# A change to a kernel

A Trainium2 kernel in raw Bass. Each change is traced through the code before it is run; then its result is given, and at the end why.

## The inputs

From the reference program:

~~~python
D_MODEL = 1024
BATCH = 1
SEQ = 1024
DEPTH = 1
DEC_BATCH = 8
DEC_SEQ = 16
PAST_LEN = 256
CHUNK = 64
QBLOCK = 128
HEAD_DIM = 64
N_HEADS = D_MODEL // HEAD_DIM
GROUP_HEADS = N_HEADS // 4
SB_HEADS = GROUP_HEADS
SWA_HEADS = GROUP_HEADS
SWA_KV_HEADS = max(1, SWA_HEADS // 2)
SWA_GROUP = SWA_HEADS // SWA_KV_HEADS
WINDOW = 128
DIFF_HEADS = GROUP_HEADS
DIFF_QK_DIM = HEAD_DIM // 2
FOX_HEADS = GROUP_HEADS
D_FF = 4 * D_MODEL
PLE_DIM = 256
NUM_BUCKETS = 32
MAX_DISTANCE = 128
T5_HEADS = SWA_HEADS + DIFF_HEADS
RMS_EPS = 1e-6
NEG_INF = -1e30
IN_WIDTHS = ((SB_HEADS * HEAD_DIM,) * 3
             + (SWA_HEADS * HEAD_DIM, SWA_KV_HEADS * HEAD_DIM, SWA_KV_HEADS * HEAD_DIM)
             + (DIFF_HEADS * HEAD_DIM,) * 3
             + (FOX_HEADS * HEAD_DIM,) * 3
             + (FOX_HEADS,))
D_IN = sum(IN_WIDTHS)
kernel_name = "hybrid_streaming_encoder_step"
_drawn_inputs = setup_inputs
def setup_inputs(seed: int = 0) -> dict:
    key = jax.random.key(seed)
    ks = jax.random.split(key, 26)
    nrm = lambda k, shape, sc: jax.random.normal(k, shape, jnp.float32) * sc
    wk = min(WINDOW, PAST_LEN)
    return {
        "x_prompt": nrm(ks[0], (BATCH, SEQ, D_MODEL), 1.0),
        "x_sample": nrm(ks[1], (DEC_BATCH, DEC_SEQ, D_MODEL), 1.0),
        "cache_a_kv": nrm(ks[2], (DEPTH, DEC_BATCH, PAST_LEN, 2, SB_HEADS, HEAD_DIM), 1.0),
        "cache_b_kv": nrm(ks[3], (DEPTH, DEC_BATCH, wk, 2, SWA_KV_HEADS, HEAD_DIM), 1.0),
        "cache_c_kv": nrm(ks[4], (DEPTH, DEC_BATCH, PAST_LEN, 2, DIFF_HEADS, HEAD_DIM), 1.0),
        "cache_d_kv": nrm(ks[5], (DEPTH, DEC_BATCH, PAST_LEN, 2, FOX_HEADS, HEAD_DIM), 1.0),
        "cache_d_logf": jax.nn.log_sigmoid(2.0 + nrm(ks[6], (DEPTH, DEC_BATCH, PAST_LEN, FOX_HEADS), 0.5)),
        "p_prompt": nrm(ks[7], (DEPTH, BATCH, SEQ, PLE_DIM), 1.0),
        "p_sample": nrm(ks[8], (DEPTH, DEC_BATCH, DEC_SEQ, PLE_DIM), 1.0),
        "g_attn": 1.0 + nrm(ks[9], (DEPTH, D_MODEL), 0.05),
        "w_in": nrm(ks[10], (DEPTH, D_MODEL, D_IN), D_MODEL ** -0.5),
        "b_f": 2.0 + nrm(ks[11], (DEPTH, FOX_HEADS), 0.1),
        "swa_sinks": nrm(ks[12], (DEPTH, SWA_HEADS), 0.5),
        "lam_q": nrm(ks[13], (DEPTH, 2, DIFF_QK_DIM), 0.1),
        "lam_k": nrm(ks[14], (DEPTH, 2, DIFF_QK_DIM), 0.1),
        "diff_gain": 1.0 + nrm(ks[15], (DEPTH, HEAD_DIM), 0.05),
        "rel_bias": nrm(ks[16], (NUM_BUCKETS, T5_HEADS), 0.1),
        "w_out": nrm(ks[17], (DEPTH, D_MODEL, D_MODEL), D_MODEL ** -0.5),
        "g_mlp": 1.0 + nrm(ks[18], (DEPTH, D_MODEL), 0.05),
        "w_up": nrm(ks[19], (DEPTH, D_MODEL, D_FF), D_MODEL ** -0.5),
        "w_down": nrm(ks[20], (DEPTH, D_FF, D_MODEL), D_FF ** -0.5),
        "w_ple_gate": nrm(ks[21], (DEPTH, D_MODEL, D_MODEL), D_MODEL ** -0.5),
        "w_ple_proj": nrm(ks[22], (DEPTH, PLE_DIM, D_MODEL), PLE_DIM ** -0.5),
        "g_final": 1.0 + nrm(ks[23], (D_MODEL,), 0.05),
    }
def setup_inputs(seed=0):
    import zlib
    import numpy as np
    out = dict(_drawn_inputs(seed))
    spreads = {}
    factors = {'cache_d_logf': 6.569, 'swa_sinks': 8.0, 'lam_q': 3.683, 'lam_k': 6.49, 'diff_gain': 3.221}
    for name, (base, spread) in spreads.items():
        noise = np.random.default_rng([zlib.crc32(name.encode()), seed]).standard_normal(out[name].shape)
        drawn = base * np.exp(spread * noise) if base else spread * noise
        out[name] = __import__('jax').numpy.asarray(drawn.astype(out[name].dtype))
    for name, factor in factors.items():
        out[name] = (out[name] * factor).astype(out[name].dtype)
    return out
~~~

## The kernel

This version passes the check below. Parts that the changes do not touch are left out, as marked.

~~~python
from contextlib import ExitStack
import concourse.bass as bass
from concourse import mybir
F32 = mybir.dt.float32
F32R = mybir.dt.float32r
ALU = mybir.AluOpType
ACT = mybir.ActivationFunctionType
AX = mybir.AxisListType
P = 128
D = 1024
SEQ = 1024
DEC_B, DEC_S, PAST = 8, 16, 256
TILES = (SEQ + DEC_B * DEC_S) // P
SAMPLE = TILES - 1
KD = D // P
HD = 64
# ... lines 17 to 27 left out
BAND = 384
# ... lines 29 to 35 left out
GROUPS = "ABCD"
DF_COL = 2816
def encoder(nc, i, o):
    with ExitStack() as ctx:
        def sem(name):
            return ctx.enter_context(nc.semaphore(name))
        proj = nc.dram_tensor("proj_rows", (TILES * P, D_IN), F32).ap()
        heads = nc.dram_tensor("head_rows", (TILES * P, D), F32).ap()
        toep = nc.dram_tensor("bias_rows", (8, P * BAND), F32).ap()
# ... lines 45 to 52 left out
        w_in = [sem(f"w_loaded{r}") for r in range(RAW)]
        w_hi = sem("w_hi_done")
        w_lo = sem("w_lo_done")
        c_in = sem("const_in")
        def w_load(sp, s, r, src, first=False):
            if not first:
                sp.wait_ge(w_lo, s - RAW + 1)
            sp.dma_start(wraw[:, r, 0:src.shape[-1]], src).then_inc(w_in[r], 16)
# ... lines 61 to 72 left out
        def rows(ap_p, ap_s, t):
            return ap_p[t * P:(t + 1) * P, :] if t < SAMPLE else ap_s
        with ExitStack() as mem:
# ... lines 76 to 82 left out
            t_in, t_wide, t_mm, t_row, t_out = (sem(n) for n in ("tab_in", "tab_wide", "tab_mm", "tab_row", "tab_out"))
            with nc.Block() as block:
                @block.sync
                def _(sp):
# ... lines 87 to 95 left out
                def _(dve):
                    dve.wait_ge(t_in, 32)
                    nc.vector.tensor_copy(tabw[:, :, :], tab[:, :].unsqueeze(2).broadcast_to((32, 8, P))).then_inc(t_wide, 1)
# ... lines 99 to 102 left out
                def _(pe):
# ... lines 104 to 107 left out
        turn_full = sem("turn_full")
        x_hi, x_lo = sem("x_hi"), sem("x_lo")
        def turn(n, src, TP, half):
            if n:
                nc.tensor.wait_ge(x_lo, 2 * (n - 1) + half + 1)
            for k in range(4):
                last = nc.tensor.transpose(TP[half][:, k * P:(k + 1) * P], src[:, (4 * half + k) * P:(4 * half + k + 1) * P], ident)
# ... lines 115 to 128 left out
        with ExitStack() as mem:
# ... lines 130 to 144 left out
            g_in = sem("g_in")
            xr_in = [sem("x_rows_in0"), sem("x_rows_in1")]
            sq, ms_d, rm_d, rs_d, xn_d = sem("x_squared"), sem("x_mean"), sem("x_root"), sem("x_rstd"), sem("x_normed_done")
            mm_full, ev_d = sem("proj_mm_full"), sem("proj_evacuated")
            st = [sem(f"proj_stored{x}") for x in range(3)]
# ... lines 150 to 165 left out
            z_in, z_v, z_a, z_pe, z_out = (sem(n) for n in ("gate_in_sem", "gate_dve", "gate_act", "gate_pe", "gate_out"))
            with nc.Block() as block:
                @block.sync
                def _(sp):
                    def load_rows(t):
                        if t >= 2:
                            sp.wait_ge(xn_d, t - 1)
                        sp.dma_start(xr[:, t % 2, :], rows(i["x_prompt"], i["x_sample"], t)).then_inc(xr_in[t % 2], 16)
# ... lines 174 to 192 left out
                    sp.dma_start(o["d_logf_prompt"].rearrange("(t p) h -> p t h", p=P), gl[:, 0:SAMPLE, :]).then_inc(z_out, 16)
                    sp.dma_start(o["d_logf_sample"], gl[:, SAMPLE, :]).then_inc(z_out, 16)
# ... lines 195 to 201 left out
                def _(pool):
# ... lines 203 to 213 left out
                def _(act):
# ... lines 215 to 258 left out
                def _(dve):
                    def scale(t):
                        dve.wait_ge(sq, t + 1)
                        nc.vector.tensor_scalar(ms[:, t:t + 1], ss[:, t:t + 1], 1.0 / D, EPS, ALU.mult, ALU.add).then_inc(ms_d, 1)
# ... lines 263 to 265 left out
                        nc.vector.scalar_tensor_tensor(xn[:, t % 2, :], xr[:, t % 2, :], rs[:, t:t + 1], gB[:, :],
                                                       ALU.mult, ALU.mult).then_inc(xn_d, 1)
# ... lines 268 to 287 left out
                    nc.vector.tensor_tensor(gx[:, :, :], gx[:, :, :], bf[:, :].unsqueeze(1).broadcast_to((P, TILES, 4)), ALU.add).then_inc(z_v, 1)
# ... lines 289 to 292 left out
                    nc.vector.tensor_tensor(new[:, :, :], masks[:, C_BK4:C_END].rearrange("p (b h) -> p b h", b=DEC_B),
                                            gl[:, SAMPLE, :].unsqueeze(1).broadcast_to((P, DEC_B, 4)), ALU.mult).then_inc(z_v, 1)
# ... lines 295 to 299 left out
                    for n, (src, dst) in enumerate(((fp, fps), (fs, fss))):
                        dve.wait_ge(z_v, 6)
                        nc.vector.tensor_tensor_scan(dst[:, :], src[:, :], src[:, :], 0.0, ALU.add, ALU.min).then_inc(z_v, 1)
                    dve.wait_ge(z_v, 8)
                    nc.vector.tensor_tensor(fsb[:, :].rearrange("p (b n) -> p b n", b=DEC_B),
                                            fss[:, PAST:PAST + DEC_S].unsqueeze(1).broadcast_to((32, DEC_B, DEC_S)),
                                            masks[0:32, C_QB:C_QB + P].rearrange("p (b n) -> p b n", b=DEC_B), ALU.mult).then_inc(z_v, 1)
# ... lines 307 to 309 left out
                def _(pe):
                    def gate_rows():
                        pe.wait_ge(z_in, 80)
                        pe.wait_ge(z_v, 3)
                        for t in range(SAMPLE):
# ... lines 315 to 320 left out
                    def gate_columns():
                        pe.wait_ge(z_v, 8)
                        for t in range(SAMPLE):
                            nc.tensor.transpose(pc[:, 4 * t:4 * t + 4], fps[:, t * P:(t + 1) * P], ident[0:4, 0:4])
                        pe.wait_ge(z_v, 9)
                        nc.tensor.matmul(pc[:, 4 * SAMPLE:4 * TILES], fsb[:, :], masks[0:32, C_QH:C_QH + 4], start=True, stop=True).then_inc(z_pe, 1)
# ... lines 327 to 357 left out
        with ExitStack() as mem:
# ... lines 359 to 361 left out
            TW = 4
            msk = sb("att_masks", [P, C_END])
            qr, kr = (sb(f"{n}_rows", [P, TILES, HD]) for n in "qk")
            kc = sb("k_cache_rows", [P, 16, HD])
            vr, vc = sb("v_rows", [P, 2, TILES, HD]), sb("v_cache_rows", [P, 2, 16, HD])
            tw = sb("rows_twice", [P, TW, 4, 2 * HD])
# ... lines 368 to 380 left out
            ot = sb("out_turned", [HD, P])
            ob = sb("head_out", [P, 2, TILES, HD])
            osq = sb("out_squared", [P, TILES, HD])
            st_ = sb("stats", [P, 64])
            lq, lk, lp = (sb(f"lam_rows_{n}", [P, 64]) for n in "qkp")
            lam = sb("lam", [P, 4])
            dg = sb("diff_gain_rows", [P, HD])
            S = [mem.enter_context(nc.psum_tensor(f"scores{x}", [P, W], F32)) for x in range(2)]
            TB = [mem.enter_context(nc.psum_tensor(f"turns{x}", [P, 512], F32)) for x in range(3)]
# ... lines 390 to 396 stand in the diff
                "read0": "bank 0 is evacuated", "read1": "bank 1", "read2": "bank 2",
                "s_full": "PE: a unit's scores are in PSUM",
                "a_abs": "A: |z|", "a_exp": "A: exp(-|z|)", "a_ln": "A: ln(1 + exp(-|z|))",
                "a_sp": "A: softplus(z)", "a_sum": "A: summed from the newest key back",
                "a_logw": "A: log weights, the scores have been read", "a_ready": "A: weights can be transposed",
                "b_max": "B: negated row maximum without the sink", "m_ready": "B, C, D: a unit's negated row maximum",
                "e_ready": "B, C, D: a unit's exponentials, its scores have been read",
# ... lines 404 to 410 stand in the diff
                "ot_read": "it is in SBUF", "o_full": "PE: a tile's output is in PSUM", "o_read": "it is in SBUF",
                "o_sum": "B: row sum with the sink", "o_recip": "B, C, D: 1 / row sum",
                "n_sq": "C: squared outputs", "n_sum": "C: their sums", "n_mean": "C: mean squares", "n_ln": "C: their logs",
                "n_rstd": "C: 1 / rms", "n_scaled": "C: outputs scaled by it", "n_done": "C: the head's output is normed",
                "bias_near": "B, C: a head's near bias with its mask", "bias_ready": "B, C: a head's bias tiles",
                "stored0": "an even head's output is stored", "stored1": "an odd head's",
            }
            q = {name: sem("att_" + name) for name in NAMES}
            JOBS = [(g, e) for g in GROUPS for e in range(2)]
            NT = TILES * len(JOBS)
            def group(i):
                return JOBS[i // TILES][0]
            def odd(i):
                return JOBS[i // TILES][1]
            def is_sample(i):
                return i % TILES == SAMPLE
# ... lines 427 to 430 left out
            def keys(i):
# ... lines 432 to 435 left out
            def blocks(i):
                return cached(group(i)) + 1 if is_sample(i) else keys(i) // P
            def first_block(i):
                return i % TILES - keys(i) // P + 1
            UNITS = [(i, m) for i in range(NT) for m in range(2 if group(i) == "C" else 1)]
            UNIT = {u: n for n, u in enumerate(UNITS)}
            def tiles_before(i, groups):
                return sum(group(x) in groups for x in range(i))
            def units_before(u, groups):
                return sum(group(x) in groups for x, _ in UNITS[:u])
            def prep_chunks(job):
                c = cached(JOBS[job][0])
                return [("prep", job, "k", 0), ("prep", job, "k", 4), ("prep", job, "q", 0), ("prep", job, "q", 4), ("prep", job, "m", 0)] + \
                    [("prep", job, "c", x) for x in range(0, DEC_B * c, 4)]
            ORDER, AFTER = prep_chunks(0), {}
            for i_ in range(NT):
                ORDER += [("tile", i_, b) for b in range(0, blocks(i_), 4)]
                AFTER[i_] = []
                nxt, t_ = i_ // TILES + 1, i_ % TILES
                if nxt < len(JOBS) and t_ <= 4:
                    AFTER[i_] = prep_chunks(nxt)[2 * t_:2 * (t_ + 1)]
                ORDER += AFTER[i_]
            WHERE = {c: n for n, c in enumerate(ORDER)}
            PREP = {c: k for k, c in enumerate(c for c in ORDER if c[0] == "prep")}
            PREP_LIST, PREPS = list(PREP), len(PREP)
            def loads(g):
                return {"A": 2, "B": 12, "C": 12, "D": 4 + DEC_B}[g]
            per = {"rows_in": 16 * 3 * len(JOBS), "job_in0": 16 * sum(map(loads, GROUPS)), "turned": len(ORDER), "s_full": len(UNITS),
                   "b_max": 2 * TILES, "m_ready": len(UNITS) - 2 * TILES, "e_ready": len(UNITS) - 2 * TILES,
                   "bd_ready": len(JOBS), "ot_full": len(JOBS), "ot_read": len(JOBS), "o_full": NT, "o_read": NT,
                   "o_sum": 2 * TILES, "b_sink": 2 * TILES, "o_recip": 6 * TILES, "prep_hi": PREPS, "twice": PREPS,
                   "f_gates": 2, "f_ready": 2, "f_scores": 2 * SAMPLE, "bias_near": 4, "bias_ready": 4,
# ... lines 468 to 474 left out
            def at(name, k):
                return (NT if name == "o_full" else 1) + per[name] * turn_of["j"] + k
# ... lines 477 to 483 left out
            def wait_tile_turned(eng, i):
                last = WHERE[("tile", i, 4 * ((blocks(i) - 1) // 4))] + 1 if i >= 0 else 0
                eng.wait_ge(q["turned"], at("turned", last))
# ... lines 487 to 502 left out
            def job_loaded(eng, job):
                e = JOBS[job][1]
                eng.wait_ge(q[f"job_in{e}"], at(f"job_in{e}", 16 * sum(loads(JOBS[x][0]) for x in range(e, job + 1, 2))))
            def evacuate_tile(eng, copy, i):
                for b in range(0, blocks(i), 4):
                    n = WHERE[("tile", i, b)]
                    k = min(4, blocks(i) - b) * P
                    eng.wait_ge(q["turned"], at("turned", n + 1))
                    eng.wait_ge(q["o_full"], at("o_full", max(i - 1, 0)))
                    copy(pt[i % 2][:, b * P:b * P + k], TB[n % 3][:, 0:k]).then_inc(q[f"read{n % 3}"], 1)
            def scale(g):
                return 32 ** -0.5 if g == "C" else HD ** -0.5
            def low_rows(g):
                return (slice(32, 64), slice(96, 128)) if g == "C" else (slice(HD, 2 * HD),)
# ... lines 517 to 520 left out
            def new_keys(ks_part, job):
                c = cached(JOBS[job][0])
                return ks_part[:, JOBS[job][1], :, P * c:P * c + DEC_S]
            def past_keys(ks_part, job, x):
                c = cached(JOBS[job][0])
                return ks_part[:, JOBS[job][1], x // c:x // c + 4 // c, 0:P * c]
            with nc.Block() as block:
                @block.sync
                def _(sp):
# ... lines 530 to 534 left out
                    def body(j):
                        for job, (g, e) in enumerate(JOBS):
# ... lines 537 to 542 left out
                            def rows_of(col, hh):
                                return proj[:, bass.ds(col + HD * hh, HD)].rearrange("(t p) d -> p t d", p=P)
                            def cache_of(col):
                                return cache[:, bass.ds(col + HD * kvh, HD)].rearrange("(s p) d -> p s d", p=P)
                            sp.wait_ge(q["twice"], at("twice", PREP[prep_chunks(job - 1)[-1]] + 1 if job else 0))
                            sp.dma_start(kr[:, :, :], rows_of(K_COL[g], kvh)).then_inc(q["rows_in"], 16)
                            sp.dma_start(qr[:, :, :], rows_of(Q_COL[g], h)).then_inc(q["rows_in"], 16)
                            sp.dma_start(kc[:, 0:nb, :], cache_of(0)).then_inc(q["rows_in"], 16)
# ... lines 551 to 553 left out
                            if g in "BC":
                                hb = h + (4 if g == "C" else 0)
                                src = toep[bass.ds(hb, 1), 127:127 + P * (BAND - 1)].rearrange("o (p c) -> (o p) c", p=P)
                                sp.dma_start(bi[:, e, :], src[:, 0:2 * P]).then_inc(done, 16)
                                src = toep[bass.ds(hb, 1), 127:127 + DEC_S * (BAND - 1)].rearrange("o (p c) -> (o p) c", p=DEC_S)
                                for b in range(DEC_B):
                                    sp.dma_start(bs[b * DEC_S:(b + 1) * DEC_S, e, 0:P + DEC_S], src[:, 0:P + DEC_S]).then_inc(done, 16)
                                src = i["rel_bias"][15, bass.ds(hb, 1)] if g == "C" else i["swa_sinks"][bass.ds(h, 1)]
                                sp.dma_start(hs[:, e:e + 1], src.partition_broadcast(P)).then_inc(done, 16)
# ... lines 563 to 570 left out
                def _(pool):
                    for name in NAMES:
                        pool.sem_inc(q[name], NT if name == "o_full" else 1)
                    pool.sem_inc(primed_sem, 1)
                    pool.wait_ge(a_in, 64)
                    def copies(j):
                        half, new = SEQ // 2, P // 2
                        for g, col in (("a", 256), ("c", 1536), ("d", 2304)):
                            yield o[f"{g}_kv_prompt"][bass.ds(j * half, half), :], proj[bass.ds(j * half, half), col:col + 512]
                            yield o[f"{g}_kv_sample"][bass.ds(j * new, new), :], proj[bass.ds(j * new + SEQ, new), col:col + 512]
                        yield o["b_kv_prompt"][bass.ds(j * new, new), :], proj[bass.ds(j * new + SEQ - P, new), 1024:1280]
                        seqs = DEC_B // 2
# ... lines 583 to 588 stand in the diff
                        wait_weights(pool, s)
                        nc.gpsimd.tensor_tensor(bd[:, :].rearrange("p (b n) -> p b n", b=DEC_B),
                                                probs(s)[:, n - DEC_S:n].unsqueeze(1).broadcast_to((P, DEC_B, DEC_S)),
                                                msk[:, C_BK:C_BK + P].rearrange("p (b n) -> p b n", b=DEC_B),
                                                ALU.mult).then_inc(q["bd_ready"], 1)
                    def norm(job):
                        e = JOBS[job][1]
                        x = ob[:, e, :, :]
                        pool.wait_ge(q["o_read"], at("o_read", TILES * (job + 1)))
                        nc.gpsimd.tensor_tensor(osq[:, :, :], x, x, ALU.mult).then_inc(q["n_sq"], 1)
                        pool.wait_ge(q["n_rstd"], at("n_rstd", e + 1))
                        nc.gpsimd.tensor_tensor(x, x, st_[:, 52:52 + TILES].unsqueeze(2).broadcast_to((P, TILES, HD)), ALU.mult).then_inc(q["n_scaled"], 1)
                        pool.wait_ge(q["n_scaled"], at("n_scaled", e + 1))
# ... lines 602 to 613 stand in the diff
                def _(act):
                    nc.scalar.preload_act_table_set("natural_log_exp_and_others")
                    act.wait_ge(a_set, 3)
                    nc.scalar.activation(lam[:, 2:4], lam[:, 0:2], ACT.Exp).then_inc(a_set, 1)
                    act.wait_ge(primed_sem, 1)
                    def prep(chunk):
                        _, job, what, x = chunk
                        g, e = JOBS[job]
                        n, c = WHERE[chunk], cached(g)
                        bank = TB[n % 3]
                        act.wait_ge(q["turned"], at("turned", n + 1))
                        if what == "k":
                            last = nc.scalar.copy(kt[0][:, e, x * P:(x + 4) * P], bank[:, :])
                        elif what == "q":
                            last = nc.scalar.mul(qt[:, e, x * P:(x + 4) * P], bank[:, :], scale(g))
                        elif what == "m":
                            nc.scalar.copy(new_keys(ks[0], job), by_sequence(bank[:, 0:P]))
                            last = nc.scalar.mul(spread(e), by_sequence(bank[:, P:2 * P]), scale(g))
                        else:
                            last = nc.scalar.copy(past_keys(ks[0], job, x), bank[:, :].rearrange("p (b n) -> p b n", b=4 // c))
                        last.then_inc(q["prep_hi"], 1)
                    def softplus(i):
                        k = tiles_before(i, "A") + 1
                        b, z = pr[weight_buffers(i)[1]][:, 0:keys(i)], S[UNIT[(i, 0)] % 2][:, 0:keys(i)]
# ... lines 638 to 643 left out
                    def stick_weights(i):
                        act.wait_ge(q["a_logw"], at("a_logw", tiles_before(i, "A") + 1))
                        wait_weights_free(act, i)
                        nc.scalar.activation(probs(i)[:, 0:keys(i)], cs[i % 2][:, 0:keys(i)], ACT.Exp).then_inc(q["a_ready"], 1)
                    def exponentials(i):
                        g, x, n = group(i), i % 2, keys(i)
                        for m in range(2 if g == "C" else 1):
                            mx, sm = (24 + 2 * x + m, 28 + 2 * (i % 4) + m) if g == "C" else (x, 8 + i % 4)
                            src = probs(i) if gated(i) else S[UNIT[(i, m)] % 2]
# ... lines 653 to 658 left out
                            nc.scalar.activation(pr[weight_buffers(i)[m]][:, 0:n], src[:, 0:n], ACT.Exp, bias=st_[:, mx:mx + 1],
                                                 accum_out=st_[:, sm:sm + 1]).then_inc(q["e_ready"], 1)
                    def norm(e):
                        act.wait_ge(q["n_mean"], at("n_mean", e + 1))
                        nc.scalar.activation(st_[:, 52:52 + TILES], st_[:, 52:52 + TILES], ACT.Ln).then_inc(q["n_ln"], 1)
                        act.wait_ge(q["n_ln"], at("n_ln", e + 1))
                        nc.scalar.activation(st_[:, 52:52 + TILES], st_[:, 52:52 + TILES], ACT.Exp, scale=-0.5).then_inc(q["n_rstd"], 1)
                    def store(j, job):
                        g, e = JOBS[job]
                        if g == "C":
                            act.wait_ge(q["n_done"], at("n_done", e + 1))
                        else:
                            act.wait_ge(q["o_read"], at("o_read", TILES * (job + 1)))
                        act.dma_start(heads[:, bass.ds(256 * GROUPS.index(g) + HD * (2 * j + e), HD)].rearrange("(t p) d -> p t d", p=P),
                                      ob[:, e, :, :]).then_inc(q[f"stored{e}"], 16)
                    def body(j):
                        for chunk in prep_chunks(0):
                            prep(chunk)
                        softplus(0)
                        for s in range(NT + 4):
                            if 1 <= s <= NT and group(s - 1) == "A":
                                stick_weights(s - 1)
                            g = group(s) if s < NT else None
                            if 2 <= s < NT + 2 and group(s - 2) != "A":
                                evacuate_tile(act, nc.scalar.copy, s - 2)
                            if g == "C":
                                exponentials(s)
                            if 2 <= s < NT + 2:
                                for chunk in AFTER[s - 2]:
                                    prep(chunk)
                            if g in ("B", "D"):
                                exponentials(s)
                            if s + 1 < NT and group(s + 1) == "A":
                                softplus(s + 1)
                            if 2 <= s < NT + 2 and is_sample(s - 2):
                                act.wait_ge(q["ot_full"], at("ot_full", (s - 2) // TILES + 1))
                                nc.scalar.copy(ot[:, :], OP[0:HD, P:2 * P]).then_inc(q["ot_read"], 1)
                            if s >= 7 and is_sample(s - 7) and group(s - 7) == "C":
                                norm(odd(s - 7))
                            late = 9 if s >= 9 and group(s - 9) == "C" and is_sample(s - 9) else 4
                            if s >= late and is_sample(s - late) and (group(s - late) == "C") == (late == 9):
# ... lines 700 to 704 left out
                def _(dve):
                    nc.vector.memset(qz[:, :, :].bitcast(F32), 0.0).then_inc(a_set, 1)
                    dve.wait_ge(a_in, 64)
                    nc.vector.tensor_tensor(lp[:, :], lq[:, :], lk[:, :], ALU.mult).then_inc(a_set, 1)
                    dve.wait_ge(a_set, 2)
                    nc.vector.tensor_reduce(lam[:, 0:2], lp[:, :].rearrange("p (m d) -> p m d", m=2), AX.X, ALU.add).then_inc(a_set, 1)
                    dve.wait_ge(a_set, 4)
                    nc.vector.scalar_tensor_tensor(lam[:, 0:1], lam[:, 2:3], LAM_INIT, lam[:, 3:4], ALU.add, ALU.subtract).then_inc(a_set, 1)
                    dve.wait_ge(a_set, 5)
                    nc.vector.tensor_scalar(lam[:, 1:2], lam[:, 0:1], -1.0, None, ALU.mult).then_inc(a_set, 1)
# ... lines 715 to 736 stand in the diff
                        n, c = WHERE[chunk], cached(g)
                        bank = TB[n % 3]
                        dve.wait_ge(q["prep_hi"], at("prep_hi", PREP[chunk] + 1))
                        if what == "k":
                            last = nc.vector.tensor_tensor(kt[1][:, e, x * P:(x + 4) * P], bank[:, :], kt[0][:, e, x * P:(x + 4) * P], ALU.subtract)
                        elif what == "q":
                            for rows_ in low_rows(g):
                                lo = qt[rows_, e, x * P:(x + 4) * P]
                                last = nc.vector.scalar_tensor_tensor(lo, bank[rows_, :], scale(g), lo, ALU.mult, ALU.subtract)
                        elif what == "m":
                            nc.vector.tensor_tensor(new_keys(ks[1], job), by_sequence(bank[:, 0:P]), new_keys(ks[0], job), ALU.subtract)
                            for rows_ in low_rows(g):
                                last = nc.vector.scalar_tensor_tensor(spread(e)[rows_], by_sequence(bank[rows_, P:2 * P]), scale(g),
                                                                      spread(e)[rows_], ALU.mult, ALU.subtract)
                        else:
                            last = nc.vector.tensor_tensor(past_keys(ks[1], job, x), bank[:, :].rearrange("p (b n) -> p b n", b=4 // c),
                                                           past_keys(ks[0], job, x), ALU.subtract)
                        last.then_inc(q[f"read{n % 3}"], 1)
                    def sample_gates(job):
                        e = JOBS[job][1]
                        job_loaded(dve, job)
                        nc.vector.tensor_scalar(bs[:, e, :], bs[:, e, :], fq[:, e, SAMPLE:TILES], -1.0, ALU.subtract, ALU.mult).then_inc(q["f_gates"], 1)
# ... lines 759 to 761 left out
                    def bias(job):
                        g, e = JOBS[job]
# ... lines 764 to 766 left out
                        if g == "B":
                            nc.vector.tensor_scalar(nhs[:, e:e + 1], hs[:, e:e + 1], -1.0, None, ALU.mult).then_inc(q["bias_near"], 1)
# ... lines 769 to 774 left out
                    def stick_breaking(i):
                        n, x, k = keys(i), i % 2, tiles_before(i, "A")
# ... lines 777 to 784 left out
                    def maximum(i):
                        g, x, n = group(i), i % 2, keys(i)
                        for m in range(2 if g == "C" else 1):
                            u = UNIT[(i, m)]
                            col = 24 + 2 * x + m if g == "C" else x
                            dve.wait_ge(q["s_full"], at("s_full", u + 1))
                            src = S[u % 2]
                            if gated(i):
                                wait_weights_free(dve, i)
                                src = probs(i)
                                nc.vector.scalar_tensor_tensor(src[:, 0:n], S[u % 2][:, 0:n], fq[:, odd(i), i % TILES:i % TILES + 1], cs[odd(i)][:, 0:n],
                                                               ALU.add, ALU.subtract).then_inc(q["f_scores"], 1)
                                dve.wait_ge(q["f_scores"], at("f_scores", sum(gated(y) for y in range(i + 1))))
                            if g != "B":
                                nc.vector.tensor_reduce(st_[:, col:col + 1], src[:, 0:n], AX.X, ALU.max, negate=True).then_inc(q["m_ready"], 1)
# ... lines 800 to 803 left out
                    def combine(i):
                        x, n, k = i % 2, keys(i), tiles_before(i, "C") + 1
# ... lines 806 to 809 left out
                        nc.vector.scalar_tensor_tensor(st_[:, 18 + x:19 + x], st_[:, sums:sums + 1], lam[:, 1:2], st_[:, 16 + x:17 + x],
                                                       ALU.mult, ALU.mult).then_inc(q["c_lam"], 1)
                        dve.wait_ge(q["c_lam"], at("c_lam", k))
                        nc.vector.scalar_tensor_tensor(p0, p1, st_[:, 18 + x:19 + x], p0, ALU.mult, ALU.add).then_inc(q["c_ready"], 1)
                    def out(i):
                        g, e, t, x = group(i), odd(i), i % TILES, i % 2
                        dst, src, rsum = ob[:, e, t, :], OP[:, HD * x:HD * (x + 1)], st_[:, 8 + i % 4:9 + i % 4]
# ... lines 817 to 819 left out
                        if g == "A":
                            nc.vector.tensor_copy(dst, src).then_inc(q["o_read"], 1)
                            return
                        if g == "C":
# ... lines 824 to 827 left out
                            dve.wait_ge(q["o_sum"], at("o_sum", tiles_before(i, "B") + 1))
                            rsum = st_[:, 44 + i % 4:45 + i % 4]
                        nc.vector.reciprocal(st_[:, 48 + i % 4:49 + i % 4], rsum).then_inc(q["o_recip"], 1)
                        dve.wait_ge(q["o_recip"], at("o_recip", tiles_before(i, "BCD") + 1))
                        nc.vector.tensor_scalar(dst, src, st_[:, 48 + i % 4:49 + i % 4], None, ALU.mult).then_inc(q["o_read"], 1)
                    def norm(e):
                        ssq = st_[:, 52:52 + TILES]
                        dve.wait_ge(q["n_sq"], at("n_sq", e + 1))
                        nc.vector.tensor_reduce(ssq, osq[:, :, :], AX.X, ALU.add).then_inc(q["n_sum"], 1)
# ... lines 837 to 856 stand in the diff
                                evacuate_tile(dve, nc.vector.tensor_copy, s - 2)
                            if 2 <= s < NT + 2:
                                for chunk in AFTER[s - 2]:
                                    prep(chunk)
                            nxt = s // TILES + 1
                            if s % TILES == 6 and nxt < len(JOBS) and JOBS[nxt][0] != "A":
                                (sample_gates if JOBS[nxt][0] == "D" else bias)(nxt)
                            if s >= 6 and is_sample(s - 6) and group(s - 6) == "C":
                                norm(odd(s - 6))
                    heads_loop(dve, body)
                @block.tensor
                def _(pe):
                    pe.wait_ge(primed_sem, 1)
                    pe.wait_ge(a_set, 7)
                    def carry_wait():
                        pe.sem_inc(pe_passed, 1)
                    def prep(chunk):
                        _, job, what, x = chunk
                        n = WHERE[chunk]
                        bank = TB[n % 3]
                        wait_read(pe, n - 3)
                        pe.wait_ge(q["twice"], at("twice", PREP[chunk] + 1))
                        carry_wait()
                        for y in range(2 if what == "m" else 4):
                            last = nc.tensor.transpose(bank[:, y * P:(y + 1) * P], tw[:, PREP[chunk] % TW, y, :], ident)
                        last.then_inc(q["turned"], 1)
                    def added(i):
                        g, e, n = group(i), odd(i), keys(i)
# ... lines 885 to 897 left out
                    def scores(i):
                        g, e, t, n, job = group(i), odd(i), i % TILES, keys(i), i // TILES
                        if t == 0:
                            own = [WHERE[c] for c in prep_chunks(job)]
# ... lines 902 to 907 left out
                        for m in range(2 if g == "C" else 1):
# ... lines 909 to 915 left out
                            own = slice(HD * m, HD * m + HD) if g == "C" else slice(0, P)
# ... lines 917 to 933 left out
                    def turn_tile(i):
                        wait_weights(pe, i)
                        src = probs(i)
                        for b in range(0, blocks(i), 4):
                            n = WHERE[("tile", i, b)]
                            wait_read(pe, n - 3)
                            for y in range(b, min(b + 4, blocks(i))):
                                block_src = src[:, y * P:(y + 1) * P]
# ... lines 942 to 945 left out
                            last.then_inc(q["turned"], 1)
                    def values(i):
                        e, nb, c = odd(i), blocks(i), cached(group(i))
                        w = pt[i % 2]
                        dst = OP[:, HD * (i % 2):HD * (i % 2 + 1)]
                        if i % TILES == 0:
                            job_loaded(pe, i // TILES)
                        for b in range(0, nb, 4):
                            wait_read(pe, WHERE[("tile", i, b)])
                        pe.wait_ge(q["o_read"], at("o_read", i))
# ... lines 956 to 960 left out
                        o_t = OP[0:HD, P:2 * P]
                        nc.tensor.matmul(o_t, vr[:, e, SAMPLE, :], w[:, c * P:(c + 1) * P], start=True, stop=False, skip_group_check=True)
# ... lines 963 to 970 left out
                        nc.tensor.transpose(dst, ot[:, :], ident[0:HD, 0:HD]).then_inc(q["o_full"], 1)
                    def body(j):
                        for chunk in prep_chunks(0):
                            prep(chunk)
                        scores(0)
                        for s in range(NT + 2):
                            if s + 1 < NT:
                                scores(s + 1)
                            if 1 <= s <= NT:
# ... lines 980 to 982 left out
                            if 1 <= s <= NT:
                                for chunk in AFTER[s - 1]:
                                    prep(chunk)
# ... lines 986 to 1009 left out
        h_add = sem("h_added")
        with ExitStack() as mem:
# ... lines 1012 to 1020 left out
            g_in = sem("g_mlp_in")
            hr_in = [sem(f"head_rows_in{x}_sem") for x in range(2)]
            xr_in = [sem(f"residual_in{x}") for x in range(2)]
            mm_full = sem("outproj_mm_full")
            sq, mean, root, rstd, normed = (sem("h_" + n) for n in ("squared", "mean", "root", "rstd", "normed_done"))
            with nc.Block() as block:
                @block.sync
                def _(sp):
# ... lines 1029 to 1034 left out
                def _(pool):
                    nc.gpsimd.dma_start(gB[:, :], i["g_mlp"].partition_broadcast(P)).then_inc(g_in, 16)
                    def load_x(n):
# ... lines 1038 to 1040 left out
                        nc.gpsimd.dma_start(xr[:, n % 2, :], rows(i["x_prompt"], i["x_sample"], t)[:, 512 * half:512 * half + 512]).then_inc(xr_in[n % 2], 16)
# ... lines 1042 to 1049 left out
                def _(act):
# ... lines 1051 to 1069 left out
                def _(dve):
# ... lines 1071 to 1085 left out
                    for t in range(TILES):
# ... lines 1087 to 1090 left out
                        nc.vector.tensor_scalar(sts[:, 1, t:t + 1], sts[:, 0, t:t + 1], 1.0 / D, EPS, ALU.mult, ALU.add).then_inc(mean, 1)
# ... lines 1092 to 1096 left out
                        nc.vector.scalar_tensor_tensor(hn[:, t % 2, :], H[:, t, :], sts[:, 3, t:t + 1], gB[:, :], ALU.mult, ALU.mult).then_inc(normed, 1)
# ... lines 1098 to 1101 left out
                def _(pe):
# ... lines 1103 to 1127 left out
        up_full, relu_d, sq_d, t_full, t_hi, t_lo, dn_full, dn_add = (
            sem("mlp_" + n) for n in ("up_full", "relu_done", "squared", "turned", "turned_hi", "turned_both", "down_full", "down_added"))
        with ExitStack() as mem:
# ... lines 1131 to 1146 left out
            with nc.Block() as block:
                @block.sync
                def _(sp):
# ... lines 1150 to 1169 left out
                def _(act):
# ... lines 1171 to 1196 left out
                def _(dve):
                    def square(b, t):
                        dve.wait_ge(relu_d, b * TILES + t + 1)
                        nc.vector.tensor_tensor(R[:, t % 2, :], R[:, t % 2, :], R[:, t % 2, :], ALU.mult).then_inc(sq_d, 1)
# ... lines 1201 to 1228 left out
                def _(pe):
# ... lines 1230 to 1271 left out
        with ExitStack() as mem:
# ... lines 1273 to 1287 left out
            g_in, p_in = sem("g_final_in"), sem("p_rows_in")
            p_full, p_hi, p_lo = sem("p_turned"), sem("p_hi_done"), sem("p_both_done")
            g_full, l_full, sig_d, gl_d, h_d = (sem("ple_" + n) for n in ("gate_full", "proj_full", "sigmoid", "gated", "h_added"))
            sq, mean, root, rstd, y_d, y_out = (sem("y_" + n) for n in ("squared", "mean", "root", "rstd", "done", "stored"))
            NH = 2 * TILES
            with nc.Block() as block:
                @block.sync
                def _(sp):
# ... lines 1296 to 1299 left out
                    for t in range(TILES):
                        sp.wait_ge(y_d, t + 1)
                        sp.dma_start(rows(o["y_prompt"], o["y_sample"], t), H[:, t, :]).then_inc(y_out, 16)
                    sp.wait_ge(y_out, 16 * TILES)
                @block.gpsimd
                def _(pool):
                    nc.gpsimd.dma_start(gF[:, :], i["g_final"].partition_broadcast(P)).then_inc(g_in, 16)
                    for n in range(NH):
                        if n >= 1:
                            pool.wait_ge(p_full, n)
                        nc.gpsimd.dma_start(prow[:, :], rows(i["p_prompt"], i["p_sample"], n % TILES)).then_inc(p_in, 16)
                @block.scalar
                def _(act):
# ... lines 1313 to 1340 left out
                def _(dve):
# ... lines 1342 to 1344 left out
                    def final(t):
                        dve.wait_ge(sq, t + 1)
                        nc.vector.tensor_scalar(sts[:, 1, t:t + 1], sts[:, 0, t:t + 1], 1.0 / D, EPS, ALU.mult, ALU.add).then_inc(mean, 1)
# ... lines 1348 to 1350 left out
                        nc.vector.scalar_tensor_tensor(H[:, t, :], H[:, t, :], sts[:, 3, t:t + 1], gF[:, :], ALU.mult, ALU.mult).then_inc(y_d, 1)
# ... lines 1352 to 1355 left out
                    for n in range(NH):
# ... lines 1357 to 1364 left out
                        nc.vector.tensor_tensor(sg[:, :], LP[n % 2][:, :], sg[:, :], ALU.mult).then_inc(gl_d, 1)
# ... lines 1366 to 1372 left out
                def _(pe):
# ... lines 1374 to 1456 left out
~~~

## The check

Each version is built for the chip and then run in the instruction-level simulator with its race detector on. The run must end, and the outputs must be finite and agree with the reference within bounds. A version can fail by a data race, a semaphore race, a deadlock, NaN or inf, wrong values, a read of memory that it has not written, or a refusal by the build. The simulator fills memory that was never written with NaN and refuses most reads of bytes that still belong to an earlier tile.

## Change 1, to the kernel above

~~~diff
--- before.py
+++ after.py
@@ -390,7 +390,7 @@
             OP = mem.enter_context(nc.psum_tensor("outs", [P, 512], F32))
             a_in, a_set, kv_out = sem("att_consts_in"), sem("att_constants_set"), sem("kv_rows_out")
             primed_sem = sem("att_primed")
-            pe_passed = sem("pe_passed_a_wait")
+            pe_passed, pool_passed = sem("pe_passed_a_wait"), sem("pool_passed_a_wait")
             NAMES = {
                 "rows_in": "loads of a head's queries and keys", "job_in0": "other loads of the even head", "job_in1": "loads of the odd head",
                 "turned": "PE: a bank of transposes is full",
@@ -404,7 +404,7 @@
                 "b_sink": "B: the sink's exponential",
                 "c_recip": "C: 1 / the second map's row sum", "c_lam": "C: the second map's factor",
                 "f_gates": "D: the sample's gates, queries less keys", "f_ready": "D: with their mask", "f_scores": "D: scores with gates",
-                "twice": "VectorE: rows of keys or queries stand twice",
+                "twice": "GpSimd: rows of keys or queries stand twice",
                 "prep_hi": "ScalarE: the high part of turned keys or queries",
                 "c_ready": "C: weights can be transposed",
                 "bd_ready": "GpSimd: the sample's weights for new keys, spread", "ot_full": "PE: the sample's output, turned",
@@ -583,6 +583,23 @@
                         bout = o["b_kv_sample"].rearrange("(b n) c -> b n c", b=DEC_B)[bass.ds(j * seqs, seqs)]
                         yield bout[:, 0:P - DEC_S, :], i["cache_b_kv"].rearrange("(b n) c -> b n c", b=DEC_B)[bass.ds(j * seqs, seqs), DEC_S:P, :]
                         yield bout[:, P - DEC_S:P, :], proj[bass.ds(j * new + SEQ, new), 1024:1280].rearrange("(b n) c -> b n c", b=seqs)
+                    def twice(chunk):
+                        _, job, what, x = chunk
+                        g, e = JOBS[job]
+                        k = PREP[chunk]
+                        pieces = [(kr, SAMPLE, 1), (qr, SAMPLE, 1)] if what == "m" else [({"k": kr, "q": qr, "c": kc}[what], x, 4)]
+                        if (what, x) == ("k", 0):
+                            pool.wait_ge(q["rows_in"], at("rows_in", 16 * 3 * (job + 1)))
+                        pool.wait_ge(q["turned"], at("turned", WHERE[PREP_LIST[k - TW]] + 1 if k >= TW else 0))
+                        pool.sem_inc(pool_passed, 1)
+                        d = HD // 2 if g == "C" else HD
+                        y0 = 0
+                        for src, y, ny in pieces:
+                            last = nc.gpsimd.tensor_copy(tw[:, k % TW, y0:y0 + ny, :].rearrange("p y (m u d) -> p (y m) u d", u=2, d=d),
+                                                         src[:, y:y + ny, :].rearrange("p y (m d) -> p (y m) d", d=d).unsqueeze(2)
+                                                         .broadcast_to((P, ny * HD // d, 2, d)))
+                            y0 += ny
+                        last.then_inc(q["twice"], 1)
                     def spread_new(job):
                         s = job * TILES + SAMPLE
                         n = keys(s)
@@ -602,12 +619,20 @@
                         nc.gpsimd.tensor_tensor(x, x, dg[:, :].unsqueeze(1).broadcast_to((P, TILES, HD)), ALU.mult).then_inc(q["n_done"], 1)
                     def body(j):
                         rows_out = list(copies(j))
+                        for chunk in prep_chunks(0) + prep_chunks(1):
+                            twice(chunk)
                         for job in range(len(JOBS)):
                             spread_new(job)
+                            if job + 2 < len(JOBS):
+                                for chunk in prep_chunks(job + 2)[0:TW]:
+                                    twice(chunk)
                             if JOBS[job][0] == "C":
                                 norm(job)
                             for dst, src in rows_out[2 * job:2 * job + 2]:
                                 nc.gpsimd.dma_start(dst, src).then_inc(kv_out, 16)
+                            if job + 2 < len(JOBS):
+                                for chunk in prep_chunks(job + 2)[TW:]:
+                                    twice(chunk)
                     heads_loop(pool, body)
                     pool.wait_ge(kv_out, 2 * 16 * 9)
                 @block.scalar
@@ -715,22 +740,6 @@
                     nc.vector.tensor_scalar(dg[:, :], dg[:, :], 1.0 - LAM_INIT, None, ALU.mult).then_inc(a_set, 1)
                     dve.wait_ge(a_set, 7)
                     dve.wait_ge(primed_sem, 1)
-                    def twice(chunk):
-                        _, job, what, x = chunk
-                        g, e = JOBS[job]
-                        k = PREP[chunk]
-                        pieces = [(kr, SAMPLE, 1), (qr, SAMPLE, 1)] if what == "m" else [({"k": kr, "q": qr, "c": kc}[what], x, 4)]
-                        if (what, x) == ("k", 0):
-                            dve.wait_ge(q["rows_in"], at("rows_in", 16 * 3 * (job + 1)))
-                        dve.wait_ge(q["turned"], at("turned", WHERE[PREP_LIST[k - TW]] + 1 if k >= TW else 0))
-                        d = HD // 2 if g == "C" else HD
-                        y0 = 0
-                        for src, y, ny in pieces:
-                            last = nc.vector.tensor_copy(tw[:, k % TW, y0:y0 + ny, :].rearrange("p y (m u d) -> p (y m) u d", u=2, d=d),
-                                                         src[:, y:y + ny, :].rearrange("p y (m d) -> p (y m) d", d=d).unsqueeze(2)
-                                                         .broadcast_to((P, ny * HD // d, 2, d)))
-                            y0 += ny
-                        last.then_inc(q["twice"], 1)
                     def prep(chunk):
                         _, job, what, x = chunk
                         g, e = JOBS[job]
@@ -837,20 +846,13 @@
                         dve.wait_ge(q["n_sum"], at("n_sum", e + 1))
                         nc.vector.tensor_scalar(ssq, ssq, 1.0 / HD, EPS, ALU.mult, ALU.add).then_inc(q["n_mean"], 1)
                     def body(j):
-                        first = prep_chunks(0)
-                        for k in range(len(first) + 2):
-                            if k < len(first):
-                                twice(first[k])
-                            if k >= 2:
-                                prep(first[k - 2])
+                        for chunk in prep_chunks(0):
+                            prep(chunk)
                         for s in range(NT + 4):
                             if s < NT:
                                 (stick_breaking if group(s) == "A" else maximum)(s)
                             if 1 <= s <= NT and group(s - 1) == "C":
                                 combine(s - 1)
-                            if s < NT:
-                                for chunk in AFTER[s]:
-                                    twice(chunk)
                             if 3 <= s < NT + 3:
                                 out(s - 3)
                             if 2 <= s < NT + 2 and group(s - 2) == "A":
~~~

### Trace

1. Hunks in order.
 - Line 390: a new semaphore `pool_passed`.
 - Line 404: only the comment on `"twice"` changes.
 - Line 583: `twice(chunk)` is defined on GpSimd. It reads `kr`, `qr`, `kc`, writes slot `k % TW` of `tw`, waits on `rows_in` and `turned`, and increments `pool_passed` and `twice`.
 - Line 602: GpSimd's `body` issues the copies. Jobs 0 and 1 come first. Inside iteration `job`, four chunks of job+2 stand before `norm(job)` and the rest stand after it.
 - Line 715: VectorE's `twice` is removed, with its waits on `rows_in` and `turned`.
 - Line 837: VectorE's `body` loses its calls and keeps `prep`.

2. Operands. `nc.gpsimd.tensor_copy` moves SBUF `kr`, `qr` or `kc` to SBUF `tw`, with no PSUM operand. For A the destination view is [128, 4, 2, 64] and the broadcast source is [128, 4, 2, 64]. For C, d = 32, so both are [128, 8, 2, 32]. The "m" chunk makes two copies with y0 = 0 and 1. Only the last increments, and each core keeps its own partitions in order. The Trainium skill's GPSIMD reference says that completion needs all eight cores' writes to have landed and that each core starts N+1 after its own share of N. The last copy's completion therefore covers the first. The operands are legal.

3. Are the bytes protected? `tw` has 4 slots. Chunk k waits for `turned` at `WHERE[PREP_LIST[k - TW]] + 1`, so the transpose that read the slot has finished. `kr` is reloaded only after `sp.wait_ge(q["twice"], ...)` reaches the previous job's last chunk. `rows_in` for job+1 rises only after that, so the wait for 48 * (job+1) cannot be met early. PE reads `tw` after `q["twice"]` reaches `PREP[chunk] + 1`. GpSimd must therefore follow PREP order: jobs 0, 1, then 2[0:4], 2[4:], 3[0:4], and so on. That holds.

4. Removed waits. VectorE's `prep` reads `bank` after `prep_hi`, and ScalarE increments `prep_hi` only after its own wait on `turned`. The bank read stays ordered without the waits that left.

5. Constants. TILES = (1024 + 128) / 128 = 9 and SAMPLE = 8. JOBS is A0, A1, B0, B1, C0, C1, D0, D1, so NT = 72. A job has five chunks plus `range(0, DEC_B * c, 4)`. `past_keys` addresses P * c past keys, so c = 2 gives 9 chunks for a 256-key cache and c = 1 gives 7. Even without the cache chunks, index 4 ("m") exists in every job.

6. First trips. Before its loop GpSimd issues jobs 0 and 1. The last chunks wait for chunks four earlier, which PE turns in the start of `body` and in AFTER[0..2] during job 0. None of these needs `bd_ready`, which belongs to tile 8. No cycle arises here.

7. Iteration job = 0. `spread_new(0)` needs tile 8's weights. PE consumes job 2's first chunks as AFTER[9], at s = 10. Can tile 8's weights be blocked by job 2? The chunks needed up to that tile are job 1's, already issued. The four chunks of job 2 follow, then DMA issues, then the rest. Chunk 4 waits for chunk 0 to be turned, which PE does at s = 10. The printed chain advances.

8. Iterations 1 to 3 repeat this, as `JOBS[job][0] == "C"` is false. The remaining chunks come right after the DMA issues, which wait on nothing in the printed lines.

9. Iteration job = 4 (C0, tiles 36 to 44). GpSimd runs `spread_new(4)`, then `prep_chunks(6)[0:4]`, then `norm(4)`, and only afterwards `prep_chunks(6)[4:]`. Does `norm(4)` need progress that requires chunk 4 of job 6?

10. Consumers of job 6. Tiles 45 to 53 have nxt = 6. AFTER[45] is chunks 0 and 1, AFTER[46] is 2 and 3, and AFTER[47] (t_ = 2) is [4:6]. PE issues `prep` for AFTER[47] at s = 48, behind `pe.wait_ge(q["twice"], at("twice", PREP[chunk] + 1))`. ScalarE and VectorE issue `prep` for AFTER[s - 2] at s = 49.

11. Needs of `norm(4)`, with e = 0. First comes `o_read` at 9 * 5 = 45, incremented by `out(44)` on VectorE at s = 47. That is reachable: at s = 47 VectorE has prepared only up to AFTER[45], and at s = 48 AFTER[46]. Those use chunks 0 to 3, all copied before `norm(4)`. GpSimd issues the squares and increments `n_sq`. Then it executes `pool.wait_ge(q["n_rstd"], at("n_rstd", e + 1))`.

12. Who increments `n_rstd`? ScalarE's `norm` does, called when `s >= 7 and is_sample(s - 7)`, that is s = 51. It waits on `n_mean`, from VectorE's `norm`, called when `is_sample(s - 6)`, that is s = 50. VectorE reaches s = 50 only past s = 49, where `for chunk in AFTER[s - 2]: prep(chunk)` waits for `prep_hi` of chunk 4 of job 6. ScalarE gives that at its own s = 49, after `turned` of the chunk. PE gives `turned` only after `twice` of the chunk. GpSimd gives `twice` only after `norm(4)` returns.

13. Could priming open the wait? `at` adds 1 for the priming increment, so with j = 0 and k = 1 the target is 2 while the semaphore stands at 1. `norm` is the only printed increment after priming. The wait is real and the cycle is closed: GpSimd on `n_rstd`, VectorE and ScalarE at s = 49, PE on `twice`. Four queues are in order, and no timing opens it. The old text had VectorE copy AFTER[47] at its own s = 47, independent of GpSimd's norm.

14. Job 5 repeats the pattern against job 7: GpSimd's `norm(5)` stands before `prep_chunks(7)[4:]`. It would stop too, if reached.

15. Weighing. The moved reads and writes of `tw`, `kr`, `qr` and `kc` are ordered by the waits of step 3, and no earlier race shows in the printed lines. The bodies of `heads_loop` and `wait_weights` are left out, but neither can supply `twice` for chunk 4. The cycle at the first C job, in the first trip of the heads loop, is certain on every schedule. The forecast is that the run stops with all engines waiting.

Verdict before the run: it deadlocks (chance of passing: 3 in 100).

### Result

The version deadlocked.

~~~text
DeadlockException: Deadlock detected!
simulate(): machine quiescent with 11 timeline(s) still parked — deadlock:
  Core 0: PL waits for ACT, ACT waits for PE, PE waits for PL.
  The program has branches, so an instruction said to be still to come may never run.
  Core 0: PL is stuck at I-2966 (TensorTensor, kernel.py:617): att_n_rstd (Sem177) is 1 and must be >= 2. ACT I-4166 (Activation, kernel.py:690) would add 1, but comes 31 instructions after I-4106, where ACT is stuck; 1 more instruction would add to it.
  Core 0: ACT is stuck at I-4106 (TensorCopy, kernel.py:655): att_turned (Sem142) is 115 and must be >= 116. PE I-6549 (Matmult, kernel.py:883) adds 1 on each pass of its loop, and PE is stuck in that loop at I-8341; 163 more instructions would add to it.
  Core 0: PE is stuck at I-8341 (EventSemaphore, just before kernel.py:883): att_twice (Sem163) is 55 and must be >= 56. PL I-2579 (TensorCopy, kernel.py:598) adds 1 on each pass of its 
~~~

## Trying a fix

Steps 9 to 13 already found this: `att_n_rstd` at 1, needing 2, holds PL in `norm(4)`. `att_twice` stands at 55 because 50 chunks of jobs 0 to 5 and four of job 6 follow priming; PE needs 56, chunk 4. The message is cut in its PE line.

~~~diff
--- before.py
+++ after.py
@@ -627,6 +627,4 @@
                                 for chunk in prep_chunks(job + 2)[0:TW]:
                                     twice(chunk)
-                            if JOBS[job][0] == "C":
-                                norm(job)
                             for dst, src in rows_out[2 * job:2 * job + 2]:
                                 nc.gpsimd.dma_start(dst, src).then_inc(kv_out, 16)
@@ -634,4 +632,6 @@
                                 for chunk in prep_chunks(job + 2)[TW:]:
                                     twice(chunk)
+                            if JOBS[job][0] == "C":
+                                norm(job)
                     heads_loop(pool, body)
                     pool.wait_ge(kv_out, 2 * 16 * 9)
~~~

All nine chunks of job 6 now precede `norm(4)`. Its last chunk waits for chunk 4 turned, by PE at s = 48, while VectorE first needs `n_sq` at s = 50, so neither blocks the other. Job 7 against `norm(5)` is alike, at s = 57 and 59. PREP order and all counts stay. The remaining risk is a race or a wait in left-out lines that the deadlock hid, which is smaller than the likelihood of a pass. Chance of passing: 85 in 100.

The patched version passed the check.

The run confirms that the new order builds, ends and passes with all copies still on GpSimd. The patched version was not run on a chip. The patch cures the fault, and the same move serves `norm(5)` before job 7's late chunks. It moves more than it must: the squares that give `n_sq` now stand behind all nine chunks, though only the `n_rstd` wait had to. The run did not test placing only that wait later.

## Why change 1 failed

An engine's queue runs in order, so a wait may not stand before work that the wait's own producer needs first, directly or through other engines. Before the change VectorE made the copies, and no GpSimd wait stood in front of them.

The rule is in the code and the message confirms it. The Trainium skill's PSUM page calls GpSimd's queue strict FIFO, so a chip would hang too (not run).

The trace in hindsight. The forecast of the trace was right, by the real cause. Steps 9 to 13 decided it. The message shows that cycle through GpSimd, ScalarE and PE; its printed part does not list VectorE, which step 13 also has waiting. Step 5 inferred the cache chunk counts, since `cached` is left out; the value 55 fits its 9 and 7. Step 15 noted that `heads_loop` and `wait_weights` are unseen, and the result settles that neither opens the cycle. Step 14's second stop, `norm(5)` before `prep_chunks(7)[4:]`, was never reached; the patched version does not have that order.

To carry over. When work moves to another engine's in-order queue, list every wait that stands before any part of it there, and follow each to its producer to see whether that producer needs, directly or through other engines, work still behind the wait.
